# A change to a kernel

A Trainium2 kernel in raw Bass. Each change is traced through the code before it is run; then its result is given, and at the end why.

## The inputs

From the reference program:

~~~python
D_MODEL = 1024
BATCH = 1
SEQ = 512
DEPTH = 2
N_A_LAYERS = DEPTH // 2
N_B_LAYERS = DEPTH - N_A_LAYERS
MLSTM_HEADS = 8
MLSTM_QK_DIM = D_MODEL // 2 // MLSTM_HEADS
MLSTM_V_DIM = D_MODEL // MLSTM_HEADS
MLSTM_CHUNK = 64
MLSTM_SPLITS = [MLSTM_HEADS * MLSTM_QK_DIM, MLSTM_HEADS * MLSTM_QK_DIM, MLSTM_HEADS * MLSTM_V_DIM,
                MLSTM_HEADS * MLSTM_V_DIM, MLSTM_HEADS, MLSTM_HEADS]
MLSTM_IN = sum(MLSTM_SPLITS)
FOX_HEADS = 16
FOX_HEAD_DIM = D_MODEL // FOX_HEADS
FOX_BLOCK = 128
D_FF = 2816
CONV_WIDTH = 3
EPS = 1e-6
GRID_W = 64
CTX_LEN = 256
CHUNK = 128
A_GROUPS = 4
A_W = D_MODEL // 2
A_GROUP_DIM = A_W // A_GROUPS
B_HEAD_DIM = 64
B_W = D_MODEL // 2
B_HEADS = B_W // B_HEAD_DIM
WIN_H = 8
WIN_W = 16
MIX_IN = 2 * A_W + 3 * B_W
MIX_OUT = A_W + B_W
CONV_K = 31
CONV_W = D_MODEL
FFN = 4 * D_MODEL
N_EVEN = (DEPTH + 1) // 2
N_ODD = DEPTH // 2
NEG = -1e30
_drawn_inputs = setup_inputs
def setup_inputs(seed=0):
    out = dict(first_inputs(seed))
    for name, value in second_inputs(seed + 1).items():
        if name != "x":
            out[name + "_2"] = value
    return out
def setup_inputs(seed=0):
    import zlib
    import numpy as np
    out = dict(_drawn_inputs(seed))
    spreads = {}
    factors = {'ctx_2': 7.063,
     'c_ctx_2': 3.069,
     'norm_g_2': 3.366,
     'ln_v_g_2': 8.0,
     'b_sp_2': 7.914,
     'rpb_2': 64.0,
     'b_pw1_2': 35.934,
     'b_dw_2': 26.412,
     'ln_c_g_2': 41.724,
     'ln_c_b_2': 64.0,
     'b_pw2_2': 64.0}
    for name, (base, spread) in spreads.items():
        noise = np.random.default_rng([zlib.crc32(name.encode()), seed]).standard_normal(out[name].shape)
        drawn = base * np.exp(spread * noise) if base else spread * noise
        out[name] = __import__('jax').numpy.asarray(drawn.astype(out[name].dtype))
    for name, factor in factors.items():
        out[name] = (out[name] * factor).astype(out[name].dtype)
    return out
~~~

## The kernel

This version passes the check below. Parts that the changes do not touch are left out, as marked.

~~~python
from contextlib import ExitStack
import concourse.bass as bass
from concourse import mybir
ALU = mybir.AluOpType
ACT = mybir.ActivationFunctionType
AX = mybir.AxisListType
F32 = mybir.dt.float32
F32R = mybir.dt.float32r
P = 128
T = 512
TB = T // P
D = 1024
# ... lines 13 to 64 left out
        for part, n in enumerate((8, 8, 6)):
# ... lines 66 to 68 left out
        for part in range(4):
# ... lines 70 to 95 left out
def build(nc, a, out, consts):
    plan, chunks = linear_plan()
    with ExitStack() as ctx:
        arena = ctx.enter_context(nc.sbuf_tensor("arena", [P, 212736 // 4], F32))
        origin = 16512
        def at(name, offset, shape, dt=F32):
            return nc.alloc_sbuf_tensor_at(name, shape, dt, offset=origin + offset)
        def sem(name):
            return ctx.enter_context(nc.semaphore(name))
        K = 1024
        HP = 64
        X = at("X", 0, [P, DT, T])
        Y = at("Y", 16 * K, [P, DT, T])
        H_hi = at("H_hi", 32 * K, [P, DT, T], F32R)
        H_lo = at("H_lo", 48 * K, [P, DT, T], F32R)
        raw = at("raw", 64 * K, [P, SLOTS, KC * GC])
        w_hi = at("w_hi", 80 * K, [P, SLOTS, KC * GC], F32R)
        w_lo = at("w_lo", 96 * K, [P, SLOTS, KC * GC], F32R)
        hid_hi = at("hid_hi", 112 * K, [P, DT, T], F32R)
        hid_lo = at("hid_lo", 128 * K, [P, DT, T], F32R)
        mod_acc = at("mod_acc", 144 * K + 128, [P, 6 * D])
        ctx_acc = at("ctx_acc", 168 * K + 128, [P, 2 * D])
        mod_w = at("mod_w", 176 * K + 128, [P, 2, 2, 512])
        VT = at("VT", 184 * K + 512, [P, VBLOCKS * P])
        S = at("S", 188 * K, [P, 4, T])
        SQ = at("SQ", 196 * K, [P, 2, T])
        SA = S[:, 0:2, :]
        Dg = at("Dg", 200 * K, [P, TB, P])
        root = Dg[:].rearrange("p b n -> p (b n)")
        o = [202 * K]
        def small(name, shape, dt=F32):
            n = 4
            for s in shape[1:]:
                n *= s
            t = at(name, o[0], shape, dt)
            o[0] += -(-n // 32) * 32
            return t
        ident = small("ident", [P, P])
        mask_ts = small("mask_ts", [P, P])
        mask_st = small("mask_st", [P, P])
# ... lines 136 to 142 stand in the diff
        stat = small("stat", [P, 8, 8])
        n1 = small("n1", [P, 8, 4])
        n2 = small("n2", [P, 8, 4])
        n3 = small("n3", [P, 8, 4])
        mx = small("mx", [P, 4, 4])
        rsum = small("rsum", [P, 4, 4])
        cs = small("cs", [P, 16])
        mods = [small(f"mod{layer}", [P, 48]) for layer in range(2)]
        cmod = small("cmod", [P, 16])
        gain1 = small("gain1", [P, 8])
        gain2 = small("gain2", [P, 8])
        cgain = small("cgain", [P, 8])
        gb = small("gb", [P, 8])
        bn = small("bn", [P, 16, 2])
        b_m = small("b_m", [8, 2])
        b_x = small("b_x", [16, 1])
        tok = small("tok", [P, 48])
        assert o[0] <= 212736, o[0]
        x_tm = at("x_tm", 16 * K, [P, TB, D])
        v_rows = at("v_rows", 112 * K, [P, VBLOCKS, P])
        gate_w = [[at(f"gw{i}_{part}", base + 2 * K * j, [P, DT, width], F32R if j else F32)
                   for j, part in enumerate(("raw", "hi", "lo"))]
                  for i, (base, width) in enumerate(((128 * K, 40), (16 * K, 16)))]
        mQ = at("mQ", 112 * K, [P, 4, T])
        mK = at("mK", 120 * K, [P, 4, T])
        mV = at("mV", 128 * K, [P, TB, 8, P + 1])
        mrows = at("mrows", 128 * K, [P, 7, T])
        o_tm = at("o_tm", 16 * K, [P, TB, D])
        mL = at("mL", 188 * K, [P, 2, 1280])
        mN = at("mN", 198 * K, [P, T])
        xK = at("xK", 112 * K, [P, DT, T])
        xV = at("xV", 128 * K, [P, TB, D])
# ... lines 175 to 181 stand in the diff
        ctx_tm = at("ctx_tm", 144 * K, [P, 2, D])
        ct = at("ct", 152 * K, [P, DT, CTX])
        ct_sq = at("ct_sq", 160 * K, [P, 2, CTX])
        g_tm = at("g_tm", 24 * K, [P, TB, 512])
        nK = at("nK", 112 * K, [P, 4, T])
        nV = at("nV", 120 * K, [P, TB, 512])
        cK = at("cK", 128 * K, [P, 4, CTX])
        cV = at("cV", 132 * K, [P, 2, 512])
        nQ = at("nQ", 136 * K, [P, 4, T])
        tbias = at("tbias", 144 * K, [P, 8, 10, 64])
        nPT = [at("nPT0", 164 * K, [P, 4, T]), at("nPT1", 176 * K + 128, [P, 4, T])]
        nVF = at("nVF", 176 * K + 128, [P, 4, T])
        nZ = at("nZ", 172 * K, [P, CTX])
        nB = at("nB", 173 * K, [P, T])
        bn_parts = at("bn_parts", 175 * K, [P, 16, 6])
        nL = [[at(f"nL{e}_{b}", where, [P, T]) for b, where in enumerate(places)]
              for e, places in enumerate(((188 * K, 190 * K, 192 * K, 194 * K), (196 * K, 198 * K, 200 * K, 173 * K)))]
        sel = at("sel", 112 * K, [P, 2, 16 * HP])
        rp = at("rp", 136 * K, [120, P])
        rm = at("rm", 137 * K, [P, 2, 8, 8])
        yp = at("yp", 112 * K, [P, 2, T + 2 * PAD])
        tap_diag = at("tap_diag", 117 * K, [P, 2, PE_TAPS, HP])
        yp_turned = at("yp_turned", 125 * K, [P, 2, T + 2 * PAD])
        taps_turned = at("taps_turned", 130 * K, [P, 8 * HALF_TAPS])
        half_ident = at("half_ident", 131 * K, [P, HP])
        G = ctx.enter_context(nc.psum_tensor("G", [P, 4, 512], F32))
        M = ctx.enter_context(nc.psum_tensor("M", [P, 4, 512], F32))
        raw_landed = [sem(f"raw_landed{i}") for i in range(SLOTS)]
        hi_done = sem("hi_done")
        lo_done = sem("lo_done")
        chunk_used = sem("chunk_used")
        pair_read = [sem(f"pair_read{p}") for p in range(2)]
        h_ready = sem("h_ready")
        h_hi = sem("h_hi")
        h_lo = sem("h_lo")
        n_sq = sem("n_sq")
# ... lines 218 to 261 left out
        row_c = sem("row_c")
        ml = {k: sem(f"ml_{k}") for k in ("bc", "n1", "e", "s", "p", "num", "den", "ss", "z", "f", "y", "t")}
        fx = {k: sem(f"fx_{k}") for k in ("bc", "n0", "s", "m", "e", "p", "t", "pt", "o", "y")}
# ... lines 265 to 285 left out
        ident4 = ident[:].unsqueeze(1).to_broadcast([P, TB, P])
        def h_ready_wait(eng, name, t):
            eng.wait_ge(h_ready, READY[name] + t + 1)
        def fill_act(act, name, ready, shift, after, n=T, after_upper=None, tiles=range(DT)):
# ... lines 290 to 300 left out
        def fill_dve(dve, name, produce, shift, after, n=T, after_upper=None):
            def low(t):
# ... lines 303 to 305 left out
                if shift:
                    ins = dve.scalar_tensor_tensor(H_lo[:, t, 0:n], S[:, t % 4, 0:n], shift(t), H_hi[:, t, 0:n],
                                                   ALU.add, ALU.subtract)
                else:
                    ins = dve.tensor_tensor(H_lo[:, t, 0:n], S[:, t % 4, 0:n], H_hi[:, t, 0:n], ALU.subtract)
# ... lines 311 to 356 left out
        def norm_act(act, name, src, ready, blocks=TB):
# ... lines 358 to 364 left out
            act.activation(root[:, 0:n], M[:, 0, 0:n], ACT.Ln, bias=eps[:, 0:1], scale=1.0 / D).then_inc(n_sd, 1)
            act.wait_ge(n_sd, i + 1)
            act.activation(root[:, 0:n], root[:, 0:n], ACT.Exp, scale=-0.5).then_inc(n_row, 1)
        def unscaled_act(act, name, source, weight, after):
            first = 8 * NORM[name]
            for t in range(DT):
# ... lines 371 to 375 left out
                act.activation(H_hi[:, t, :], X[:, t, :], ACT.Copy, scale=weight(t)).then_inc(h_hi, 1)
            norm_act(act, name, None, None)
        def unscaled_dve(dve, name, weight, t):
            dve.wait_ge(h_hi, FILL[name] + t + 1)
            dve.scalar_tensor_tensor(H_lo[:, t, :], X[:, t, :], weight(t), H_hi[:, t, :], ALU.mult,
                                     ALU.subtract).then_inc(h_lo, 1)
# ... lines 382 to 385 left out
        def norm_dve(dve, name, blocks=TB):
            dve.wait_ge(n_row, NORM[name] + 1)
            return root[:, 0:blocks * P]
        def pre_dve(dve, name, src, gain, shift, after, blocks=TB):
# ... lines 390 to 413 left out
        def split_lo(dve, chunk):
            j = chunk % SLOTS
            dve.wait_ge(hi_done, chunk + 1)
            dve.tensor_tensor(w_lo[:, j, :], raw[:, j, :], w_hi[:, j, :], ALU.subtract).then_inc(lo_done, 1)
# ... lines 418 to 448 left out
        def gate_weights_dve(dve, n):
            dve.wait_ge(g_hi, n + 1)
            dve.tensor_tensor(gate_w[n][2][:], gate_w[n][0][:], gate_w[n][1][:], ALU.subtract).then_inc(g_lo, 1)
        def ffn1_act(act, layer):
# ... lines 453 to 455 left out
            for part in range(3):
                def up(i, p, g):
                    u = g + (base + 8 * part)
                    act.wait_ge(hid_l, g + (base + 8 * part) + 1)
                    for h in range(2):
# ... lines 461 to 465 left out
                        act.activation(S[:, h, :], SQ[:, h, :], ACT.Identity, bias=VT[:, ds(t + cb, 1)],
                                       scale=VT[:, ds(t + (cw + 88), 1)]).then_inc(f_a, 1)
# ... lines 468 to 487 left out
        def ffn1_dve(dve, link, layer, spare=None):
            base = HIDDEN[f"f{layer}"]
            cw = ROW["ffn_conv_w"] + 132 * layer
            for part in range(3):
                def up(i, p, g):
# ... lines 493 to 502 left out
                    dve.tensor_tensor(SQ[:, 0, :], G[:, 2 * p, :], root, ALU.mult).then_inc(f_u, 1)
                    dve.tensor_tensor(SQ[:, 1, :], G[:, 2 * p + 1, :], root, ALU.mult).then_inc(pair_read[p], 1)
# ... lines 505 to 516 left out
                    dve.tensor_tensor(hid_lo[:, ds(g, 1), :], S[:, 3:4, :], hid_hi[:, ds(g, 1), :],
                                      ALU.subtract).then_inc(hid_l, 1)
# ... lines 519 to 574 left out
        def pool_mod(pool):
            pool.wait_ge(h_lo, FILL["pre0"] + 8)
            mod_loads(pool, 0, 48)
            pool.wait_ge(fx["y"], FOX_HEADS // 2)
# ... lines 579 to 609 left out
        def mod_columns(pe, layer):
            count = 3 if layer else 4
            pe.wait_ge(mod_e, 4 * layer + count)
            for r in range(count):
                for q in range(4):
                    first = 16 * r + q
                    mm = pe.matmul(M[:, 3, first:first + 13:4], mod_source(r)[:, q * P:q * P + P], ident[:, 0:P:32],
                                   start=(r == 0 and q == 0), stop=(r == count - 1 and q == 3), skip_group_check=True)
            mm.then_inc(mod_s, 1)
        def mod_first(dve, link, layer):
            dve.wait_ge(mod_s, layer + 1)
            mod = mods[layer]
            b = ROW["b_mod_2"] + 48 * layer
            gr = ROW["norm_g_2"] + 16 * layer
            if layer == 0:
                link(dve.tensor_tensor(cmod[:], M[:, 3, 48:64], VT[:, b:b + 16], ALU.add))
                link(dve.scalar_tensor_tensor(cgain[:], cmod[:, 8:16], 1.0, VT[:, gr:gr + 8], ALU.add, ALU.mult))
            link(dve.tensor_tensor(mod[:, 0:16], M[:, 3, 0:16], VT[:, b:b + 16], ALU.add))
            dve.scalar_tensor_tensor(gain1[:], mod[:, 8:16], 1.0, VT[:, gr:gr + 8], ALU.add,
                                     ALU.mult).then_inc(mod_ok, 1)
        def mod_rest(dve, link, layer):
            dve.wait_ge(mod_s, layer + 1)
            dve.wait_ge(mod_ok, 2 * layer + 1)
            mod = mods[layer]
            b = ROW["b_mod_2"] + 48 * layer
            gr = ROW["norm_g_2"] + 16 * layer
            link(dve.tensor_tensor(mod[:, 16:48], M[:, 3, 16:48], VT[:, b + 16:b + 48], ALU.add))
            if layer == 1:
                link(dve.tensor_tensor(gb[:], mod[:, 16:24], VT[:, ROW["b_pw2_2"]:ROW["b_pw2_2"] + 8], ALU.mult))
            dve.scalar_tensor_tensor(gain2[:], mod[:, 32:40], 1.0, VT[:, gr + 8:gr + 16], ALU.add,
                                     ALU.mult).then_inc(mod_ok, 1)
        log_row = S[:, 0, :]
        m_at = [0, 512, 896, 1152]
        def m_part(h, s):
            return mL[:, h % 2, m_at[s]:m_at[s] + T - s * P]
        def mlstm_pe(pe, linear, linear_units, gate_rows, from_h, squares_behind):
            h0 = from_h("pre0")
            mode = {"q": "F", "k": "F", "v": "T", "o": "T"}
            def row_turns():
                pe.wait_ge(row_c, 2)
                for q, r in enumerate((4, 2)):
                    for b in range(TB):
                        mm = pe.transpose(M[:, 3, (q * TB + b) * 8:(q * TB + b) * 8 + 8],
                                          mrows[0:8, r, b * P:b * P + P], ident[0:8, 0:8])
                mm.then_inc(row_t, 1)
# ... lines 655 to 661 stand in the diff
                return pe.matmul(M[:, bank, col:col + T - s * P], mK[hs, h // 2, s * P:s * P + P],
                                 mQ[hs, h // 2, s * P:T], start=(col == 0), stop=True, skip_group_check=True)
            def values(h):
                pe.wait_ge(ml["p"], 4 * h + 4)
                if h:
                    pe.wait_ge(ml["y"], h)
                wait_read(pe, f"m_v{h // 2}", 0)
                for b in range(TB):
                    for s in range(b + 1):
                        mm = pe.matmul(M[:, 2 + b // 2, (b % 2) * (P + 1):(b % 2 + 1) * (P + 1)],
                                       m_part(h, s)[:, (b - s) * P:(b - s) * P + P], mV[:, s, h, :],
                                       start=(b % 2 == 0 and s == 0), stop=(b % 2 == 1 and s == b),
                                       skip_group_check=True)
                mm.then_inc(ml["num"], 1)
            def turn(t, bank):
                pe.wait_ge(ml["y"], t + 1)
                for b in range(TB):
                    mm = pe.transpose(bank[:, b * P:b * P + P], o_tm[:, b, t * P:t * P + P], ident[:])
                mm.then_inc(ml["t"], 1)
            def early_turns(first):
                for t in (first, first + 1):
                    if t < 4:
                        wait_read(pe, f"m_o{3 - t // 2 % 2}", 0)
                        wait_read(pe, f"m_v3", 0)
                    else:
                        pe.wait_ge(h_lo, FILL["mlstm"] + t - 3)
                    turn(t, G[:, t % 4, :])
            for name in MIX_FIRST[1:]:
                units = linear_units(name, H_hi, H_lo, mode[name[2]], need=h0)
                if name == "m_k0":
                    next(units)
                    pe.wait_ge(setup_c, 2)
                    pe.wait_ge(n_sd, NORM["pre0"] + 1)
                    for b in range(TB):
                        mm = pe.transpose(M[:, 1, b:b + 1], log_row[0:1, b * P:b * P + P], ident[0:1, 0:1])
                    mm.then_inc(log_t, 1)
# ... lines 698 to 741 left out
        def mlstm_act(act):
            def evacuations(name):
                g = int(name[3])
                if name[2] == "q":
                    def out(i, p, _):
                        act.activation(two(mQ, g), G[:, 2 * p:2 * p + 2, :], ACT.Copy,
                                       scale=0.125).then_inc(pair_read[p], 1)
# ... lines 749 to 751 left out
                elif name[2] == "v":
                    def out(i, p, _):
# ... lines 754 to 756 left out
                        for b in range(TB):
                            one = act.activation(mV[:, b, 2 * g:2 * g + 2, 0:P],
                                                 tokens_out(p)[:, b].rearrange("p (h n) -> p h n", h=2), ACT.Copy,
                                                 scale=token_root[:, b:b + 1])
                        one.then_inc(pair_read[p], 1)
                else:
                    def out(i, p, _):
                        for b in range(TB):
                            one = act.activation(o_tm[:, b, g * GC:g * GC + GC], tokens_out(p)[:, b], ACT.Sigmoid,
                                                 scale=token_root[:, b:b + 1])
# ... lines 767 to 776 left out
            act.activation(token_root[:], log_T[:], ACT.Exp, scale=-0.5).then_inc(log_c, 1)
# ... lines 778 to 782 left out
            act.wait_ge(row_c, 1)
            act.activation(mrows[0:8, 2, :], mrows[0:8, 2, :], ACT.Exp, scale=-1.0).then_inc(row_c, 1)
            for name in MIX_FIRST[2:]:
                finish(evacuations(name))
            def decays(h):
                act.wait_ge(ml["bc"], h + 1)
# ... lines 789 to 791 left out
                for s in range(TB):
                    part, bias = m_part(h, s), gates_T[:, 0, s, h:h + 1]
                    one = act.activation(part[:, 0:P], mN[:, s * P:s * P + P], ACT.Exp, bias=bias)
                    if s < 3:
                        one = act.activation(part[:, P:T - s * P], M[:, 0, (s + 1) * P:T], ACT.Exp, bias=bias,
                                             scale=-1.0)
# ... lines 798 to 806 left out
            def factor(h):
                act.wait_ge(ml["z"], h + 1)
                act.activation(n3[:, h, :], n2[:, h, :], ACT.Ln, scale=1.0 / P).then_inc(ml["f"], 1)
                act.wait_ge(ml["f"], 2 * h + 1)
                act.activation(n3[:, h, :], n3[:, h, :], ACT.Exp, scale=-0.5).then_inc(ml["f"], 1)
# ... lines 812 to 832 left out
            fill_turned(act, range(6, 8))
        def turned(t):
            return G[:, t % 4, :] if t < 6 else M[:, t - 6, :]
        def fill_turned(act, tiles):
            for t in tiles:
                act.wait_ge(chunk_used, used_after("m_o3"))
                act.wait_ge(ml["t"], t + 1)
                act.activation(H_hi[:, t, :], turned(t), ACT.Copy, scale=vt("mlstm_norm", t)).then_inc(h_hi, 1)
        def low_turned(dve, tiles):
            for t in tiles:
                dve.wait_ge(h_hi, FILL["mlstm"] + t + 1)
                dve.scalar_tensor_tensor(H_lo[:, t, :], turned(t), vt("mlstm_norm", t), H_hi[:, t, :], ALU.mult,
                                         ALU.subtract).then_inc(h_lo, 1)
        def mlstm_dve(dve, link, spare):
            lows = lambda name: group_steps(dve, name, split_lo, None, None if name == "m_q0" else spare)
            finish(lows("m_q0"))
            dve.wait_ge(c_dma, 64)
            dve.wait_ge(g_mm, 1)
            dve.wait_ge(n_row, NORM["pre0"] + 1)
            link(dve.tensor_tensor(mrows[0:8, 1, :], M[32:40, 2, :], root[32:40, :], ALU.mult))
            link(dve.tensor_scalar(mrows[0:8, 1, :], mrows[0:8, 1, :], b_m[:, 1:2], None, ALU.add))
            dve.scalar_tensor_tensor(mrows[0:8, 2, :], mrows[0:8, 1, :], -1.0, mrows[0:8, 1, :], ALU.mult,
                                     ALU.min).then_inc(row_d, 1)
            link(dve.tensor_tensor(mrows[0:8, 0, :], M[0:8, 2, :], root[0:8, :], ALU.mult))
            link(dve.tensor_scalar(mrows[0:8, 0, :], mrows[0:8, 0, :], b_m[:, 0:1], None, ALU.add))
            link(dve.memset(mrows[0:8, 6, :], 1.0))
            dve.wait_ge(cs_ready, 1)
            link(dve.tensor_scalar(cs[:], cs[:], 1.0, None, ALU.add))
            link(dve.reciprocal(cs[:], cs[:]))
            link(dve.tensor_tensor(cs[:], cs[:], VT[:, ROW["c_2"]:ROW["c_2"] + 16], ALU.mult))
            keys = lows("m_k0")
            next(keys)
            dve.wait_ge(row_a, 2)
            link(dve.scalar_tensor_tensor(mrows[0:8, 1, :], mrows[0:8, 1, :], 0.0, mrows[0:8, 2, :], ALU.min,
                                          ALU.subtract))
            link(dve.tensor_tensor_scan(mrows[0:8, 3, :], mrows[0:8, 6, :], mrows[0:8, 1, :], 0.0, ALU.mult, ALU.add))
# ... lines 869 to 875 stand in the diff
            dve.wait_ge(log_c, 1)
            dve.scalar_tensor_tensor(gates_T[:, 0], log_T[:].unsqueeze(2).to_broadcast([P, TB, 8]), -0.5,
                                     M[:, 3, 0:32].rearrange("p (b h) -> p b h", h=8), ALU.mult, ALU.add)
            dve.tensor_copy(gates_T[:, 1].rearrange("p b h -> p (b h)"), M[:, 3, 32:64])
            dve.memset(mV[:, :, :, P:P + 1], 1.0)
            finish(lows("m_o0"))
            finish(lows("m_v1"))
            def masked(h):
                dve.wait_ge(ml["bc"], h + 1)
                if h:
                    dve.wait_ge(ml["e"], 4 * h)
                dve.tensor_tensor(mN[:].rearrange("p (b n) -> p b n", b=4),
                                  mask_st[:].unsqueeze(1).to_broadcast([P, TB, P]),
                                  M[:, 0, :].rearrange("p (b n) -> p b n", b=4), ALU.subtract).then_inc(ml["n1"], 1)
            masked(0)
            finish(lows("m_o1"))
            def weighted(h, s, piece, bank, col):
                dve.wait_ge(ml["s"], 3 * h + piece)
                dve.wait_ge(ml["e"], 4 * h + s + 1)
                part = m_part(h, s)
                dve.tensor_tensor(part, M[:, bank, col:col + T - s * P], part, ALU.mult).then_inc(ml["p"], 1)
            def denominators(h):
                dve.wait_ge(ml["num"], h + 1)
                den = M[:, 2:4, P:2 * P + 2:P + 1]
                d2 = n1[:, h, :].rearrange("p (a b) -> p a b", a=2)
                least = gates_T[:, 1, :, h].rearrange("p (a b) -> p a b", a=2)
                link(dve.scalar_tensor_tensor(d2, den, -1.0, least, ALU.mult, ALU.max))
                dve.tensor_tensor(d2, den, d2, ALU.max).then_inc(ml["den"], 1)
                dve.wait_ge(ml["den"], h + 1)
                link(dve.tensor_tensor(n1[:, h, :], n1[:, h, :], n1[:, h, :], ALU.mult))
                dve.wait_ge(ml["ss"], h + 1)
                dve.scalar_tensor_tensor(n2[:, h, :], n1[:, h, :], EPS * P, stat[:, h, 0:4], ALU.mult,
                                         ALU.add).then_inc(ml["z"], 1)
            def output(h):
                dve.wait_ge(ml["f"], 2 * h + 2)
                wait_read(dve, f"m_o{h // 2}", 0)
# ... lines 912 to 957 left out
        def fox_pe(pe, linear, linear_units, from_h, squares_behind):
            def scores(n):
                q, b = n // TB, n % TB
                if b == 0 and q % 2 == 0:
                    wait_read(pe, f"x_q{q // 2}", 0)
                if n:
                    pe.wait_ge(fx["m"], 2 * n)
                for e in range(2):
                    hs = slice(HP * e, HP * e + HP)
                    mm = pe.matmul(M[:, e, 0:(b + 1) * P], xQ[hs, q, b * P:b * P + P], xK[hs, q, 0:(b + 1) * P],
                                   start=True, stop=True)
                mm.then_inc(fx["s"], 1)
            def turn(n, e):
                b = n % TB
                if 2 * n + e:
                    pe.wait_ge(fx["pt"], 2 * n + e)
                pe.wait_ge(fx["p"], 2 * n + e + 1)
                for s in range(b + 1):
                    place = s if e == 0 else b - s
                    mm = pe.transpose(M[:, 2, place * P:place * P + P], probs(e, b)[:, s * P:s * P + P], ident[:])
                mm.then_inc(fx["t"], 1)
            def values(q):
                pe.wait_ge(fx["pt"], 8 * q + 8)
                pe.wait_ge(fx["n0"], min(2 * q + 6, FOX_HEADS))
                if q:
                    pe.wait_ge(fx["y"], q)
                for s in range(TB):
                    for e in range(2):
                        h = 2 * q + e
                        mm = pe.matmul(M[HP * e:HP * e + HP, 3, s * P:T], xV[:, s, HP * h:HP * h + HP], key_probs(e, s),
                                       start=(s == 0), stop=(s == TB - 1), skip_group_check=True)
                mm.then_inc(fx["o"], 1)
            def row(h):
                if h == 0:
                    pe.wait_ge(row_c, 5)
                elif h // 2 >= 3:
# ... lines 994 to 1003 stand in the diff
            row(1)
            def woven():
                for name in FOX_STAGES[1:]:
                    yield from linear_units(name, H_hi, H_lo, need=from_h("pre1"), every=1)
            work = woven()
            next(work)
            next(work)
            wait_all_read(pe, "kv_k")
            scores(0)
            next(work)
            next(work)
            outs = linear_units("x_out", H_hi, H_lo, need=from_h("fox"), behind=squares_behind("post1"), every=1)
            def unit(n):
                if n < WOVEN_STEPS:
                    next(work)
            for n in range(FOX_STEPS):
                q, b = n // TB, n % TB
                if n == WOVEN_STEPS:
                    finish(work)
                unit(n)
                if b == 2 and q:
                    values(q - 1)
                if n >= 2:
                    turn(n - 2, 0)
                unit(n)
                if n >= 28:
                    next(outs)
                if n >= 2:
                    turn(n - 2, 1)
                if b < 2 and q < FOX_PAIRS - 1:
                    row(2 * (q + 1) + b)
                if n < FOX_STEPS - 1:
                    scores(n + 1)
            for n in (FOX_STEPS - 2, FOX_STEPS - 1):
                for e in range(2):
                    turn(n, e)
                    if n < FOX_STEPS - 1:
                        next(outs)
            values(FOX_PAIRS - 1)
            finish(outs)
        def fox_act(act):
            def high(t):
                h_ready_wait(act, "pre1", t)
                act.activation(H_hi[:, t, :], S[:, t % 4, :], ACT.Copy).then_inc(h_hi, 1)
            def evacuations(name):
                g = int(name[3])
                if name[2] == "q":
                    def out(i, p, _):
                        if g == 0:
                            act.wait_ge(row_c, 5)
                        act.activation(two(xQ, g), G[:, 2 * p:2 * p + 2, :], ACT.Copy,
                                       scale=0.125).then_inc(pair_read[p], 1)
                else:
                    def out(i, p, _):
                        act.activation(two(Y, g), G[:, 2 * p:2 * p + 2, :], ACT.Tanh,
                                       scale=0.5).then_inc(pair_read[p], 1)
                return group_steps(act, name, split_hi, out)
            act.wait_ge(mod_s, 1)
            keys = group_steps(act, "kv_k", split_hi, None)
            next(keys)
            next(keys)
            act.wait_ge(row_d, 2)
            act.activation(rows[0:16, 2, :], rows[0:16, 2, :], ACT.Exp).then_inc(row_a, 1)
            act.wait_ge(row_a, 3)
            act.activation(rows[0:16, 6, :], rows[0:16, 2, :], ACT.Ln, bias=1.0).then_inc(row_a, 1)
# ... lines 1069 to 1075 stand in the diff
            for t in range(KC):
                high(t)
            next(keys)
            act.wait_ge(chunk_used, used_after("kv_k"))
            for t in range(KC, DT):
                high(t)
            finish(keys)
            def exps(n, e):
                b = n % TB
                act.wait_ge(fx["m"], 2 * n + e + 1)
                act.activation(probs(e, b), probs(e, b), ACT.Exp, bias=mx[:, b, 2 * e + 1:2 * e + 2], scale=-1.0,
                               accum_out=rsum[:, b, 2 * e:2 * e + 1]).then_inc(fx["e"], 1)
            def turned(n, e):
                q, b = n // TB, n % TB
                if b == 0 and q:
                    act.wait_ge(fx["o"], q)
                act.wait_ge(fx["t"], 2 * n + e + 1)
                act.activation(turned_probs(e, b), M[:, 2, 0:(b + 1) * P].rearrange("p (s n) -> p s n", n=P),
                               ACT.Copy).then_inc(fx["pt"], 1)
            def row(h):
                act.wait_ge(fx["bc"], h + 1)
                act.activation(xN0[:, h % 4, :], M[:, 3, :], ACT.Copy).then_inc(fx["n0"], 1)
            def mixed(t):
                act.wait_ge(fx["y"], t + 1)
                act.activation(H_hi[:, t, :], Y[:, t, :], ACT.Copy).then_inc(h_hi, 1)
            act.preload_act_table_set(EXP_TANH)
            row(0)
            finish(evacuations("x_q0"))
            row(1)
            def woven():
                for name in FOX_STAGES[1:]:
                    yield from evacuations(name)
            work, taken = woven(), 0
            for n in range(FOX_STEPS):
                q, b = n // TB, n % TB
                exps(n, 0)
# ... lines 1112 to 1114 left out
                if n >= 2:
                    turned(n - 2, 1)
                if b < 2 and q < FOX_PAIRS - 1:
                    row(2 * (q + 1) + b)
                for _ in range(evacuated_by(n - 1, 3) - taken):
                    next(work)
                    taken += 1
                if n == WOVEN_STEPS:
                    finish(work)
                    act.wait_ge(chunk_used, used_after("x_g3"))
                for t in {26: (0, 1), 27: (2, 3), 28: (4,), 29: (5,)}.get(n, ()):
                    mixed(t)
            for e in range(2):
                turned(FOX_STEPS - 2, e)
            mixed(6)
            for e in range(2):
                turned(FOX_STEPS - 1, e)
            mixed(7)
            act.preload_act_table_set(LN_EXP)
        def fox_dve(dve, link):
            def produce(t):
                if t >= KC:
                    dve.wait_ge(h_lo, FILL["pre1"] + t - 3)
                dve.scalar_tensor_tensor(S[:, t % 4, :], X[:, t, :], vt("norm_mix_pre", 8 + t), root, ALU.mult,
                                         ALU.mult).then_inc(h_ready, 1)
            def low(t):
                dve.wait_ge(h_hi, FILL["pre1"] + t + 1)
                dve.tensor_tensor(H_lo[:, t, :], S[:, t % 4, :], H_hi[:, t, :], ALU.subtract).then_inc(h_lo, 1)
            def keys_out(i, p, g):
                dve.tensor_tensor(two(xK, g), G[:, 2 * p:2 * p + 2, :], root.unsqueeze(1).to_broadcast([P, 2, T]),
                                  ALU.mult).then_inc(pair_read[p], 1)
            lows = group_steps(dve, "kv_k", split_lo, keys_out)
            dve.wait_ge(g_mm, 2)
            link(dve.tensor_tensor(rows[0:16, 1, :], M[0:16, 2, :], root[0:16, :], ALU.mult))
            link(dve.tensor_scalar(rows[0:16, 1, :], rows[0:16, 1, :], b_x[:, 0:1], None, ALU.add))
# ... lines 1150 to 1156 stand in the diff
            dve.wait_ge(row_a, 4)
            link(dve.scalar_tensor_tensor(rows[0:16, 3, :], rows[0:16, 1, :], 0.0, rows[0:16, 6, :], ALU.min,
                                          ALU.subtract))
            dve.tensor_tensor_scan(rows[0:16, 4, :], rows[0:16, 5, :], rows[0:16, 3, :], 0.0, ALU.mult,
                                   ALU.add).then_inc(row_c, 1)
            next(lows)
# ... lines 1163 to 1169 stand in the diff
            next(lows)
            for t in range(KC):
                produce(t)
            for t in range(KC):
                low(t)
                produce(t + KC)
            next(lows)
            for t in range(KC, DT):
                low(t)
            finish(lows)
            def logits(n, e):
                q, b = n // TB, n % TB
                h, first = 2 * q + e, b * P
                out, least = probs(e, b), 3.0e38
                dve.wait_ge(fx["s"], n + 1)
                if q:
                    dve.wait_ge(fx["t"], 2 * (n - TB) + e + 1)
                dve.memset(tok[:, 16 + 4 * e + b:17 + 4 * e + b], 0.0)
                if b:
                    link(dve.tensor_tensor_reduce(out[:, 0:first], M[:, e, 0:first], xN0[:, h % 4, 0:first], -1.0, least,
                                                  ALU.add, ALU.min, mx[:, b, 2 * e:2 * e + 1]))
                    dve.memset(tok[:, 24 + 4 * e + b:25 + 4 * e + b], 0.0)
                    least = mx[:, b, 2 * e:2 * e + 1]
                dve.tensor_tensor_reduce(out[:, first:first + P], M[:, e, first:first + P], xN1[e][:, first:first + P],
                                         -1.0, least, ALU.add, ALU.min, mx[:, b, 2 * e + 1:2 * e + 2]).then_inc(fx["m"], 1)
            def scaled(n, e):
                b = n % TB
                dve.wait_ge(fx["e"], 2 * n + e + 1)
                link(dve.reciprocal(rsum[:, b, 2 * e + 1:2 * e + 2], rsum[:, b, 2 * e:2 * e + 1]))
                dve.tensor_scalar(probs(e, b), probs(e, b), rsum[:, b, 2 * e + 1:2 * e + 2], None,
                                  ALU.mult).then_inc(fx["p"], 1)
            def masked(h):
                dve.wait_ge(fx["n0"], h + 1)
                link(dve.tensor_tensor(xN1[h % 2][:].rearrange("p (b n) -> p b n", b=4),
                                       xN0[:, h % 4, :].rearrange("p (b n) -> p b n", b=4),
                                       mask_ts[:].unsqueeze(1).to_broadcast([P, TB, P]), ALU.add))
            def output(q):
                dve.wait_ge(fx["o"], q + 1)
                if q % 2 == 0:
                    wait_read(dve, f"x_g{q // 2}", 0)
                dve.scalar_tensor_tensor(Y[:, q, :], Y[:, q, :], 1.0, M[:, 3, :], ALU.add, ALU.mult).then_inc(fx["y"], 1)
            def mixed(t):
                dve.wait_ge(h_hi, FILL["fox"] + t + 1)
                dve.tensor_tensor(H_lo[:, t, :], Y[:, t, :], H_hi[:, t, :], ALU.subtract).then_inc(h_lo, 1)
# ... lines 1214 to 1269 left out
        def bias_rows_pe(pe):
            pe.wait_ge(rp_dma, 64)
            pe.transpose(M[:, 2, 0:120], rp[:], ident[0:120, 0:120]).then_inc(tb_t, 1)
# ... lines 1273 to 1297 left out
        def gating_turns(pe):
            pe.wait_ge(wsp_dma, 16)
            for g in range(4):
                mm = pe.transpose(M[:, 2, g * P:g * P + P], S[:, 0, g * P:g * P + P], ident[:])
# ... lines 1302 to 1313 left out
        def gating_stats(dve, link):
            dve.tensor_tensor(Dg[:], ident4, VT[:, ROW["b_sp_2"]:ROW["b_sp_2"] + 4].unsqueeze(2).to_broadcast(
# ... lines 1316 to 1324 left out
        def gating_centred(dve, link):
            dve.wait_ge(sg_r, 2)
            for j in range(16):
                v = g_tm[:, j // 4, (j % 4) * P:(j % 4) * P + P]
                one = dve.tensor_scalar(v, v, bn[:, j, 0:1], bn[:, j, 1:2], ALU.subtract, ALU.mult)
            one.then_inc(sg_n, 1)
        def gating_products(dve, link):
            dve.wait_ge(sg_b, 1)
            for g in range(4):
                dve.wait_ge(sg_m, g + 1)
                link(dve.scalar_tensor_tensor(S[:, 2 + g % 2, :].rearrange("p (b n) -> p b n", b=4),
                                              M[:, g, :].rearrange("p (b n) -> p b n", b=4), vt("ln_v_g_2", g),
                                              nB[:, g * P:g * P + P].unsqueeze(1).to_broadcast([P, 4, P]),
# ... lines 1338 to 1351 left out
        def near_pe(pe, linear, linear_units, from_h, squares_behind):
# ... lines 1353 to 1370 left out
            def turn(n, e):
# ... lines 1372 to 1375 left out
                for s in range(4):
                    col = (s + 2 * (b == 0)) % 4 * P
                    mm = pe.transpose(M[:, 2, s * P:s * P + P], nL[e][b][:, col:col + P], ident[:])
# ... lines 1379 to 1403 left out
            for g in range(2):
                wait_read(pe, "n_v", g)
                for b in range(TB):
                    for m in range(2):
                        col = GC * (b % 2) + P * m
                        mm = pe.transpose(M[:, 2 * g + b // 2, col:col + P], nVF[:, 2 * g + m, b * P:b * P + P], ident[:])
# ... lines 1410 to 1450 left out
        def near_act(act):
            def evacuations(name):
                g = int(name[3])
                def out(i, p, _):
                    for m in range(2):
                        if name[2] == "q":
                            one = act.activation(nQ[:, 2 * g + m, :].rearrange("p (q r c) -> p q r c", q=4, r=8),
                                                 G[:, 2 * p + m, :].rearrange("p (r q c) -> p q r c", q=4, r=8),
                                                 ACT.Copy, scale=0.125)
# ... lines 1460 to 1472 left out
            def exps(n, e):
# ... lines 1474 to 1476 left out
                act.activation(part, part, ACT.Exp, bias=mx[:, b, 2 * e + 1:2 * e + 2], scale=-1.0,
# ... lines 1478 to 1502 left out
            act.activation(bn[:, :, 1:2], bn[:, :, 1:2], ACT.Exp, scale=-0.5).then_inc(sg_r, 1)
# ... lines 1504 to 1535 left out
        def near_dve(dve, link):
# ... lines 1537 to 1569 left out
            def mixed(t):
                dve.wait_ge(h_hi, FILL["mix"] + t + 1)
                dve.tensor_tensor(H_lo[:, t, :], Y[:, t, :], H_hi[:, t, :], ALU.subtract).then_inc(h_lo, 1)
# ... lines 1573 to 1597 left out
        def add_to_x(dve, link, name, mod, first, behind=None, spare=None, norm=None):
# ... lines 1599 to 1628 left out
        def ffn2_dve(dve, link, layer):
# ... lines 1630 to 1632 left out
            for part in range(4):
                base = HIDDEN[f"s{layer}"] + 4 * part
                def up(i, p, g):
# ... lines 1636 to 1638 left out
                    dve.tensor_tensor(two(hid_lo, g), S[:, 2:4, :], two(hid_hi, g), ALU.subtract).then_inc(hid_l, 1)
# ... lines 1640 to 1646 left out
        def second_pe(pe, linear, linear_units, norm, from_h, squares_behind):
# ... lines 1648 to 1695 left out
            for t in range(DT):
# ... lines 1697 to 1699 left out
                for b in range(TB):
                    mm = pe.transpose(G[:, t % 4, b * P:b * P + P], S[:, t % 4, b * P:b * P + P], ident[:])
# ... lines 1702 to 1761 left out
        def plain(act, name, dst, src=None, func=ACT.Copy, scale=1.0, then=None):
            def evacuate(i, p, g):
# ... lines 1764 to 1767 left out
                act.activation(dst(g), s, func, scale=scale).then_inc(pair_read[p], 1)
# ... lines 1769 to 1771 left out
        def second_dve(dve, link):
# ... lines 1773 to 1831 left out
            def low(t):
                dve.wait_ge(h_hi, FILL["conf"] + t + 1)
                dve.tensor_tensor(H_lo[:, t, :], Y[:, t, :], H_hi[:, t, :], ALU.subtract).then_inc(h_lo, 1)
# ... lines 1835 to 1919 left out
        def _(pool):
# ... lines 1921 to 1928 left out
            pool.tensor_tensor(half_ident[:], ident[:, 0:HP], ident[:, HP:P], ALU.add).then_inc(cv_h, 1)
            pool.wait_ge(cv_h, 1)
            pool.wait_ge(cv_x, 2)
            each = half_ident[:].unsqueeze(1).to_broadcast([P, HALF_TAPS, HP])
            for t in range(DT):
                p = t % 2
                pool.wait_ge(cv_pe, t + 1)
                pool.tensor_tensor(tap_diag[:, p, 0:HALF_TAPS], each,
                                   taps[:, V_TAPS:V_TAPS + HALF_TAPS, t:t + 1].to_broadcast([P, HALF_TAPS, HP]),
                                   ALU.mult).then_inc(cv_w, 1)
                pool.tensor_tensor(tap_diag[:, p, HALF_TAPS:PE_TAPS], each,
                                   turned[:, :, t:t + 1].to_broadcast([P, HALF_TAPS, HP]),
                                   ALU.mult).then_inc(cv_w, 1)
        @block.tensor
        def _(pe):
# ... lines 1944 to 2032 left out
            def x_turn(t):
# ... lines 2034 to 2037 left out
                for b in range(TB):
                    mm = pe.transpose(x_bank(t)[:, b * P:b * P + P], x_tm[:, b, t * P:t * P + P], ident[:])
# ... lines 2040 to 2049 left out
            pe.transpose(G[:, 0, 0:P], v_rows[:, 0, :], ident[:]).then_inc(setup_t, 1)
# ... lines 2051 to 2058 left out
            for r in range(1, VBLOCKS):
                bank, col = 1 + 2 * ((r - 1) // 4), (r - 1) % 4 * P
                mm = pe.transpose(M[:, bank, col:col + P], v_rows[:, r, :], ident[:])
# ... lines 2062 to 2066 left out
            def ctx_turns(g, p):
                pe.wait_ge(ctx_dma, 16)
                for t in (2 * g, 2 * g + 1):
                    if t >= 2:
                        pe.wait_ge(ct_c, t - 1)
                    for b in range(2):
                        mm = pe.transpose(M[:, 2 + t % 2, b * P:b * P + P], ctx_tm[:, b, t * P:t * P + P], ident[:])
# ... lines 2074 to 2102 left out
            for b in range(TB):
                mm = pe.transpose(M[:, 1, b:b + 1], root[0:1, b * P:b * P + P], ident[0:1, 0:1])
# ... lines 2105 to 2113 left out
        def _(act):
            act.dma_start(ident[:], consts["ident"]).then_inc(i_dma, 16)
# ... lines 2116 to 2122 left out
            for t in range(DT):
                act.wait_ge(x_ready, t + 1)
                act.activation(H_hi[:, t, :], X[:, t, :], ACT.Copy, scale=vt("norm_mix_pre", t)).then_inc(h_hi, 1)
# ... lines 2126 to 2139 left out
            act.activation(log_row, M[:, 0, :], ACT.Ln, bias=eps[:, 0:1], scale=1.0 / D).then_inc(n_sd, 1)
            act.wait_ge(n_sd, NORM["pre0"] + 1)
            act.activation(root, log_row, ACT.Exp, scale=-0.5).then_inc(n_row, 1)
            act.wait_ge(setup_c, 2)
            act.activation(cs[:], VT[:, ROW["c_2"]:ROW["c_2"] + 16], ACT.Exp, scale=-1.0).then_inc(cs_ready, 1)
# ... lines 2145 to 2159 left out
            def kv_values_out(i, p, g):
                act.wait_ge(root_c, 1)
                for b in range(TB):
                    one = act.activation(xV[:, b, g * GC:g * GC + GC], tokens_out(p)[:, b], ACT.Copy,
                                         scale=root_T[:, b:b + 1])
# ... lines 2165 to 2272 left out
def shape_constants():
# ... lines 2274 to 2286 left out
    return {"ident": np.eye(P, dtype=np.float32), "mask": mask, "mask_t": np.ascontiguousarray(mask.T),
# ... lines 2288 to 2305 left out
~~~

## The check

Each version is built for the chip and then run in the instruction-level simulator with its race detector on. The run must end, and the outputs must be finite and agree with the reference within bounds. A version can fail by a data race, a semaphore race, a deadlock, NaN or inf, wrong values, a read of memory that it has not written, or a refusal by the build. The simulator fills memory that was never written with NaN and refuses most reads of bytes that still belong to an earlier tile.

## Change 1, to the kernel above

~~~diff
--- before.py
+++ after.py
@@ -136,7 +136,7 @@
         ones = small("ones", [P, P])
         eps = small("eps", [P, 1])
         gates_T = small("gates_T", [P, 3, TB, 8])
-        sel_x = small("sel_x", [16, 16], F32R)
+        sel_x = small("sel_x", [48, 16], F32R)
         root_T = small("root_T", [P, TB])
         log_T = small("log_T", [P, TB])
         token_root = small("token_root", [P, TB])
@@ -175,7 +175,10 @@
         xQ = at("xQ", 144 * K, [P, DT, T])
         rows = at("rows", 144 * K, [P, 8, T])
         xL = at("xL", 160 * K, [P, 2, 10 * P])
-        x_row = at("x_row", 172 * K, [16, 2, T], F32R)
+        x_row = at("x_row", 172 * K, [48, T], F32R)
+        x_row_zero = at("x_row_zero", 172 * K, [32, T])
+        m_row = at("m_row", 200 * K, [40, T], F32R)
+        m_high = at("m_high", 138 * K, [8, T], F32R)
         xN0 = at("xN0", 176 * K + 128, [P, 4, T])
         xN1 = [at("xN1_0", 170 * K, [P, T]), at("xN1_1", 200 * K, [P, T])]
         xPT = at("xPT", 188 * K, [P, 24 * P])
@@ -655,7 +658,7 @@
             def row(h):
                 if h:
                     pe.wait_ge(ml["p"], 4 * h - 1)
-                pe.matmul(M[:, 0, :], ident[0:8, h:h + 1].to_broadcast([8, P]), root[0:8, :], start=True,
+                pe.matmul(M[:, 0, :], sel_x[0:40, h:h + 1].to_broadcast([40, P]), m_row[:], start=True,
                           stop=True).then_inc(ml["bc"], 1)
             def score(h, s, bank, col):
                 hs = slice(HP * (h % 2), HP * (h % 2) + HP)
@@ -869,7 +872,12 @@
             link(dve.tensor_tensor(mrows[0:8, 4, :], mrows[0:8, 0, :], mrows[0:8, 3, :], ALU.subtract))
             link(dve.tensor_tensor_scan(root[0:8, :], mrows[0:8, 6, :], mrows[0:8, 4, :], 0.0, ALU.mult, ALU.max))
             link(dve.tensor_tensor(mrows[0:8, 2, :], mrows[0:8, 3, :], root[0:8, :], ALU.add))
-            dve.scalar_tensor_tensor(root[0:8, :], log_row[0:8, :], 0.5, root[0:8, :], ALU.mult, ALU.add).then_inc(row_c, 1)
+            dve.tensor_copy(sel_x[0:32, :], ident[0:32, 0:16])
+            dve.tensor_copy(sel_x[32:48, :], ident[32:48, 32:48])
+            link(dve.scalar_tensor_tensor(root[0:8, :], log_row[0:8, :], 0.5, root[0:8, :], ALU.mult, ALU.add))
+            link(dve.tensor_copy(m_high[:], root[0:8, :]))
+            link(dve.tensor_tensor(m_row[32:40, :], root[0:8, :], m_high[:], ALU.subtract))
+            dve.tensor_copy(m_row[0:8, :], m_high[:]).then_inc(row_c, 1)
             finish(keys)
             finish(lows("m_v0"))
             dve.wait_ge(row_t, 1)
@@ -994,10 +1002,8 @@
                     pe.wait_ge(fx["y"], h // 2 - 2)
                 if h:
                     pe.wait_ge(fx["n0"], h)
-                chosen = sel_x[:, h:h + 1].to_broadcast([16, P])
-                for part in range(2):
-                    mm = pe.matmul(M[:, 3, :], chosen, x_row[:, part, :], start=(part == 0), stop=(part == 1))
-                mm.then_inc(fx["bc"], 1)
+                pe.matmul(M[:, 3, :], sel_x[:, h:h + 1].to_broadcast([48, P]), x_row[:], start=True,
+                          stop=True).then_inc(fx["bc"], 1)
             linear("kv_k", H_hi, H_lo, need=from_h("kv"))
             row(0)
             linear("x_q0", H_hi, H_lo, need=from_h("pre1"))
@@ -1069,7 +1075,7 @@
             next(keys)
             next(keys)
             act.wait_ge(row_c, 3)
-            act.activation(x_row[:, 0, :], rows[0:16, 4, :], ACT.Copy, scale=-1.0).then_inc(row_c, 1)
+            act.activation(x_row[0:16, :], rows[0:16, 4, :], ACT.Copy, scale=-1.0).then_inc(row_c, 1)
             next(keys)
             next(keys)
             act.wait_ge(chunk_used, used_after("kv_k") - 1)
@@ -1150,7 +1156,7 @@
             dve.scalar_tensor_tensor(rows[0:16, 2, :], rows[0:16, 1, :], -1.0, rows[0:16, 1, :], ALU.mult,
                                      ALU.min).then_inc(row_d, 1)
             link(dve.memset(rows[0:16, 5, :], 1.0))
-            dve.tensor_copy(sel_x[:], ident[0:16, 0:16])
+            link(dve.memset(x_row_zero[:], 0.0))
             next(lows)
             next(lows)
             next(lows)
@@ -1163,7 +1169,7 @@
             next(lows)
             next(lows)
             dve.wait_ge(row_c, 4)
-            dve.scalar_tensor_tensor(x_row[:, 1, :], rows[0:16, 4, :], -1.0, x_row[:, 0, :], ALU.mult,
+            dve.scalar_tensor_tensor(x_row[32:48, :], rows[0:16, 4, :], -1.0, x_row[0:16, :], ALU.mult,
                                      ALU.subtract).then_inc(row_c, 1)
             next(lows)
             next(lows)
~~~

### Trace

1. The hunks in diff order.
   - `sel_x` grows from [16, 16] to [48, 16], F32R.
   - `x_row` goes from [16, 2, T] to [48, T] at 172 K. `x_row_zero` is F32 [32, T] at the same bytes. `m_row` is F32R [40, T] at 200 K and `m_high` is F32R [8, T] at 138 K.
   - mLSTM `row(h)` becomes one F32R matmul over 40 partitions into M bank 0.
   - The DVE setup fills `sel_x`, `m_high` and `m_row`, and `row_c` moves to the last copy.
   - The fox `row(h)` becomes one matmul over 48 partitions into M bank 3.
   - ACT writes `x_row[0:16]`.
   - The fox copy of `sel_x` gives way to a linked memset.
   - DVE writes the low part to `x_row[32:48]`.

2. Space. `sel_x` costs 16*4 = 64 bytes per partition before and after, so `small` advances by the same amount. `x_row` now covers 172 K to 174 K, half of its old range. `m_row` covers 200 K to 202 K, which is exactly `Dg`, that is `root`. `m_high` covers 138 K to 140 K. `mrows` starts at 128 K with 2 K per index, so `m_high` is `mrows[:, 5, :]`.

3. Does anything live in `mrows` index 5? The printed lines use indices 0, 1, 2, 3, 4 and 6. `gate_w[0]` ends at 132 K + 1280 bytes. `mV` spans 128 K to 144 K + 128 and does cover `m_high`. The last reader of `m_high` is `dve.tensor_copy(m_row[0:8, :], m_high[:]).then_inc(row_c, 1)`. PE reads `mrows` indices 4 and 2 only after `pe.wait_ge(row_c, 2)`, and then raises `row_t`. The DVE memset into `mV` follows `dve.wait_ge(row_t, 1)`. The ACT wait before its `mV` writes is in left-out lines 754 to 756. It already has to protect the PE reads of `mrows`, and those come after the same `row_c` value.

4. The DVE sequence for `m_row`, by values. Let v be the result of 0.5*log_row + root on rows 0:8, linked. `m_high` = round(v), linked. `m_row[32:40]` = v - `m_high`, with both inputs starting at partition 0 and the output at 32, also linked. Last, `m_row[0:8]` overwrites `root[0:8]` with `m_high`. The subtraction has finished reading `root[0:8]` by then, because it is linked. No read-after-write in this chain lacks a link.

5. The two `sel_x` copies have no link. Can PE read `sel_x` before they land? The later increment on `row_c` comes from an instruction on the same engine, after several linked ones. The Trainium skill's VectorE page says that a next operation not held may start before the pipe is empty, and that one intervening operation removed the stale read it measured. Here three instructions, all of them with link waits, stand between the copies and the one that carries the increment. They are 16 elements wide, ahead of 512-element ones. The order holds.

6. What does mLSTM `row(h)` compute? Rows 0:32 of `sel_x` are `ident[0:32, 0:16]`: column h has its one at row h. Rows 32:48 are `ident[32:48, 32:48]`: column h has its one at row 32+h. For h = 0 the sum is m_row[0] + m_row[32]; for h = 3 it is rows 3 and 35; for h = 7 it is rows 7 and 39, the last row of the 40. Each gives high + low. Columns 8 to 15 are not chosen here, so rows 8 to 31 meet zeros.

7. Rows 8 to 31 of `m_row` are never written under that name. Could a NaN times zero enter? Those bytes are `root` rows 8 to 31. `act.activation(root, log_row, ACT.Exp, scale=-0.5)` writes all 128 partitions with finite values, from a logarithm with `eps` as bias. DVE waits for it with `dve.wait_ge(n_row, NORM["pre0"] + 1)` before the chain that ends in `row_c` 2, so PE is ordered after that ACT write as well. The zero weights make their value irrelevant. These bytes are F32 data read as F32R. The Trainium skill does not say whether a build traces rounding across tensors that share bytes. Every write under the names `m_row`, `sel_x` and `x_row` is F32R.

8. Who loses `root` rows 32 to 39? Their gate reader, `M[32:40, 2, :]` times `root[32:40, :]`, is a linked DVE instruction far earlier. A later reader of the full `root` would already be broken by the old in-place write of rows 0:8. Later full writers of `root` had to follow PE's reads of rows 0:8, and the new matmul is that same reader with more rows. `mN` stops at 200 K and `mL` at 198 K, so nothing in the head loop touches `m_row`.

9. The `row` semaphores. `ml["bc"]` still rises by one per head, and row(1) still waits for `ml["p"]` 3. `row_c` reaches 1 from DVE and 2 from ACT as before. The PE wait ahead of row(0) is partly hidden; `row_turns` shows `row_c` >= 2, and its exact position relative to row(0) is in left-out lines. The old version needed the same value for `root[0:8]`.

10. Fox writes. DVE memsets partitions 0:32 of 172 K to 174 K, linked. The scan then raises `row_c` to 3. ACT waits with `act.wait_ge(row_c, 3)` and writes `x_row[0:16]`, raising it to 4. DVE waits for 4 and writes `x_row[32:48]` = -rows4 - high, raising it to 5. PE waits for 5. Rows 0:16, 16:32 and 32:48 are all written, so no NaN remains. The inputs of the low-part instruction both start at partition 0.

11. The memset comes earlier than the old first write at 172 K. Is a former owner still reading? `ctx_acc` spans 168 K + 128 to 176 K + 128 and is read by `mod_columns(pe, 0)`, which ends in `mod_s`. In the same stage DVE already writes `rows[0:16, 1, :]` at 146 K, inside `mod_acc`, which the same PE group reads. `mod_first` on DVE waits for `mod_s` 1 to form `cgain`. Its call site is left out. `ct_sq` ends at 162 K, `xL` at 170 K and `xN1_0` at 172 K, all clear of the new bytes. `nZ` and `nB` belong to the later layer.

12. The fox selection: h = 0 takes rows 0 and 32, h = 9 takes 9 and 41, h = 15 takes 15 and 47. Rows 16 to 31 have zero weight and zero data. The removed fox copy wrote the same identity that the mLSTM stage now provides, and no printed line overwrites `sel_x` between. `fx["bc"]` still rises once per row. The output is 512 fp32 columns, one bank, started and stopped by one matmul.

13. Weighing. No fault was found in ordering, values, counts or space. The riskiest access is PE's read of `m_row` rows 8 to 31 through the alias of `root`, closed by the full-partition Exp into `root` and the DVE wait on `n_row`. What remains open is a builder rule on F32R producers and the hidden call sites. The forecast is that this version passes.

Verdict before the run: it passes the check (chance of passing: 82 in 100).

### Result

The version read memory that it had not written, or went out of bounds.

~~~text
RuntimeError: Attempt to read data for sbuf tensor m_row_115 (id: 73) accessed memory that's potentially conflicting with
  - Dg_64 (line 102, 
~~~

## Trying a fix

The message refuses a read of `m_row_115` (id: 73) because bytes in it may still belong to `Dg_64`. `(line 102,` belongs to the `Dg_64` entry, where the text is cut. `m_row` and `Dg` share 200 K. The change writes `m_row[32:40]` and `m_row[0:8]`, but `row(h)` reads all 40 partitions with `m_row[:]`. Partitions 8 to 31 were last written through `root`, a view of `Dg`; zero weights do not excuse the read. Step 7 weighed values, not ownership. The repair must write partitions 8 to 31 under the name `m_row`, after the subtraction has read `root[0:8]`. A DVE zero copy from partition 0 does it. Fox repeats the slip: `x_row` partitions 16 to 31 are written only as `x_row_zero`, so that write needs the name `x_row`.

~~~diff
--- before.py
+++ after.py
@@ -177,5 +177,4 @@
         xL = at("xL", 160 * K, [P, 2, 10 * P])
         x_row = at("x_row", 172 * K, [48, T], F32R)
-        x_row_zero = at("x_row_zero", 172 * K, [32, T])
         m_row = at("m_row", 200 * K, [40, T], F32R)
         m_high = at("m_high", 138 * K, [8, T], F32R)
@@ -878,4 +877,5 @@
             link(dve.tensor_copy(m_high[:], root[0:8, :]))
             link(dve.tensor_tensor(m_row[32:40, :], root[0:8, :], m_high[:], ALU.subtract))
+            link(dve.tensor_copy(m_row[0:32, :], ident[0:32, 32:33].to_broadcast([32, T])))
             dve.tensor_copy(m_row[0:8, :], m_high[:]).then_inc(row_c, 1)
             finish(keys)
@@ -1157,5 +1157,5 @@
                                      ALU.min).then_inc(row_d, 1)
             link(dve.memset(rows[0:16, 5, :], 1.0))
-            link(dve.memset(x_row_zero[:], 0.0))
+            link(dve.tensor_copy(x_row[0:32, :], ident[0:32, 32:33].to_broadcast([32, T])))
             next(lows)
             next(lows)
~~~

Column 32 of `ident` is zero on partitions 0 to 31, so both copies write F32R zeros under the names that PE reads. In the head stage the linked subtraction has already read `root[0:8]`, and the linked zero copy precedes the high part and `row_c`. Space shrinks by an alias only, and `row_c` keeps its counts. The remaining risks are a rule on the broadcast source, the partition grain of the ownership check, and a hidden fault in the fox stage. A pass is more likely than not. Chance of passing: 80 in 100.

The patched version passed the check.

The run confirms that zero copies under the names `m_row` and `x_row` satisfy the check (the patched version was not run on a chip). The bytes they replace were finite or already zero and met zero weights, so every matmul sum stays the same and only the check is quieted. The patch gives up the alias `x_row_zero` and adds one linked DVE copy. The fox hunk was not tested alone, so its need is not proven.

## Why change 1 failed

The rule comes from the message and the check's text: a matmul read like this one may not touch bytes that still belong to an earlier tensor, whatever weight they meet. Before the change `row(h)` read `root[0:8, :]`, written under that same name, and both parts of `x_row` were written in full under theirs.

On a chip the old bytes in rows 8:32 would be finite `root` values times the zero weights of `sel_x`, so they add nothing. By the code this fault looks like the checker's objection only (not run on a chip).

The trace in hindsight. Step 7 went wrong. It asked whether a NaN could enter and whether a build traces rounding, and took it as enough that "Those bytes are `root` rows 8 to 31", finite and ordered; it did not ask which tensor owns them. It stated itself that they are "never written under that name", yet the check refuses this matmul's read of bytes owned by another tensor whatever their value.

Step 10 made the same mistake: rows 16:32 of `x_row` were written only as `x_row_zero`, a separate tensor, so "all written" did not hold by name. The patched version has neither gap.

Step 8 argued that the matmul is "that same reader with more rows". The old one read `root[0:8, :]`, under the owner's name; the new one reads by another name. Step 13 ranked this read riskiest, then closed it with the Exp into `root` and a wait, which give finite values and an order but no ownership.

Step 4 took the `m_row[0:8]` overwrite as safe for `root[0:8]`, which holds.

To carry over. When a read is widened over padding partitions in a tensor laid over another, check that every partition read was written under the read tensor's own name after the other tensor last wrote it, even where zero weights make the old bytes harmless.
